# A change to a kernel

A Trainium2 kernel in raw Bass. Each change is traced through the code before it is run; then its result is given, and at the end why.

## The inputs

From the reference program:

~~~python
D_MODEL = 1024
BATCH = 1
SEQ = 512
DEPTH = 2
DEC_BATCH = 1
DEC_SEQ = 32
PAST_LEN = 128
CHUNK = 64
N_EVEN = (DEPTH + 1) // 2
N_ODD = DEPTH // 2
ALPHA = (2 * DEPTH) ** 0.25
BETA = (8 * DEPTH) ** -0.25
LN_EPS = 1e-5
D_MIX = D_MODEL
GLA_HEADS = 4
GLA_DV = D_MIX // 2 // GLA_HEADS
GLA_DK = GLA_DV // 2
GLA_GATE_RANK = 16
GLA_GATE_TAU = 16.0
POOL_GROUPS = 4
POOL_WIDTH = D_MIX // 2
POOL_CH = POOL_WIDTH // POOL_GROUPS
POOL_WINDOWS = (2, 4, 8, 16)
POOL_HIST = 15
D_IN_EVEN = 2 * GLA_HEADS * GLA_DK + 2 * GLA_HEADS * GLA_DV + GLA_GATE_RANK + POOL_WIDTH
MLA_HEADS = 8
MLA_NOPE = 64
MLA_ROPE = 32
MLA_V = 64
MLA_Q_RANK = 256
MLA_KV_RANK = 128
ROPE_THETA = 10000.0
ATTN_Q_BLOCK = 128
MLA_SCALE = (MLA_NOPE + MLA_ROPE) ** -0.5
GMLP_GROUPS = 4
GMLP_WIDTH = D_MIX - MLA_HEADS * MLA_V
GMLP_CH = GMLP_WIDTH // GMLP_GROUPS
GMLP_CHUNK = 128
D_IN_ODD = MLA_Q_RANK + MLA_KV_RANK + MLA_ROPE + 2 * GMLP_WIDTH
N_GROUPS = 4
EXPERTS_PER_GROUP = 8
TOP_K = 2
~~~

The reference program's inputs, by name, type and shape:

~~~text
x_prompt: float32 [1, 512, 1024]
x_sample: float32 [1, 32, 1024]
state_gla: float32 [1, 1, 4, 64, 128]
state_pool: float32 [1, 1, 15, 512]
cache_mla_ckv: float32 [1, 1, 128, 128]
cache_mla_kpe: float32 [1, 1, 128, 32]
w_in_even: float32 [1, 1024, 2064]
w_gate_up: float32 [1, 16, 256]
b_gate: float32 [1, 256]
gla_norm_g: float32 [1, 128]
pool_w: float32 [1, 4, 128, 128]
pool_scale: float32 [1, 512]
w_out_even: float32 [1, 1024, 1024]
w_in_odd: float32 [1, 1024, 1440]
mla_q_norm_g: float32 [1, 256]
mla_w_uq: float32 [1, 256, 768]
mla_kv_norm_g: float32 [1, 128]
mla_w_uk: float32 [1, 128, 512]
mla_w_uv: float32 [1, 128, 512]
gmlp_norm_g: float32 [1, 512]
gmlp_norm_b: float32 [1, 512]
gmlp_ws: float32 [1, 4, 128, 128]
gmlp_bs: float32 [1, 4, 128]
w_out_odd: float32 [1, 1024, 1024]
ln_mix_g: float32 [2, 1024]
ln_mix_b: float32 [2, 1024]
router_group_w: float32 [2, 1024, 4]
router_group_b: float32 [2, 4]
router_expert_w: float32 [2, 1024, 32]
router_expert_b: float32 [2, 32]
expert_w1: float32 [2, 32, 1024, 256]
expert_w3: float32 [2, 32, 1024, 256]
expert_w2: float32 [2, 32, 256, 1024]
ln_ffn_g: float32 [2, 1024]
ln_ffn_b: float32 [2, 1024]
~~~

## The kernel

This version passes the check below. Parts that the changes do not touch are left out, as marked.

~~~python
import concourse.bass as bass
from concourse import mybir
from contextlib import ExitStack
import numpy as np
F32 = mybir.dt.float32
I32 = mybir.dt.int32
U32 = mybir.dt.uint32
ALU = mybir.AluOpType
ACT = mybir.ActivationFunctionType
AX = mybir.AxisListType
P = 128
DM = 1024
KT = DM // P
SEQ, DEC, PAST = 512, 32, 128
TOK = SEQ + DEC
ROWS = [128, 128, 128, 128, 32]
NT = len(ROWS)
# ... lines 18 to 35 left out
GH, GK, GV, GR = 4, 64, 128, 16
# ... lines 37 to 40 left out
def constant_table():
# ... lines 42 to 58 left out
    for w in (2, 4, 8, 16):
# ... lines 60 to 63 left out
        before = (i[:, None] - P) > (i[None, :] - w)
        put(c, f"before{w}", before / w)
        put(c, f"history{w}", ((np.arange(15)[:, None] - 15) > (np.arange(DEC)[None, :] - w)) / w)
    put(c, "causal", ((i[:, None] <= i[None, :]) & (chunk[:, None] == chunk[None, :])) * 1.0)
    inv = (10000.0 ** (-np.arange(16, dtype=np.float32) * 2.0 / 32)).astype(np.float32)
    pos = np.concatenate([np.arange(SEQ), PAST + np.arange(DEC)])
# ... lines 70 to 94 left out
class Stage(ExitStack):
# ... lines 96 to 98 left out
    def sb(self, name, shape, dt=F32):
        return self.enter_context(self.nc.sbuf_tensor(self.prefix + name, shape, dt))
    def sem(self, name):
        self.sems.append(self.nc.alloc_semaphore(self.prefix + "s_" + name))
        return self.sems[-1]
# ... lines 104 to 111 left out
        self.sem, self.n = sem, 0
# ... lines 113 to 116 left out
class Norm:
    def __init__(self, nc, sb, sem, name, ring=2, by_act=False):
# ... lines 119 to 156 left out
    def scalar(self, act, t, n, src=None):
        A, i = self.nc.scalar, t % self.ring
        act.wait_ge(self.var, t + 1)
        A.activation(self.rstd[0:n, i:i + 1], self.ve[0:n, i:i + 1], ACT.Sqrt).then_inc(self.root, 1)
        if self.by_act and t < NT - 1:
            act.wait_ge(self.root, t + 1)
            A.activation(self.shift[0:n, i:i + 1], self.neg[0:n, i:i + 1], ACT.Copy, scale=self.rstd[0:n, i:i + 1]).then_inc(self.shifted, 1)
# ... lines 164 to 183 left out
        self.S, self.layer, self.more = S, layer, None
# ... lines 185 to 209 left out
class Logits:
    FIRST = 2 * (Weights.W13 + Weights.W2)
    def __init__(self, nc, S, W, order, banks):
        self.nc, self.S, self.W, self.order, self.banks = nc, S, W, order, banks
# ... lines 214 to 232 left out
    def turn(self, pe, i):
        t = self.order[i]
        n = ROWS[t]
        for h in range(2):
# ... lines 237 to 239 left out
            for q in range(4):
                k = 4 * h + q
                mm = self.nc.tensor.transpose(self.S.bank[self.banks[m % 4]][:, q * P:q * P + n], self.S.x_tok[0:n, t, k * P:(k + 1) * P], self.S.ident("ident")[0:n, 0:n])
            mm.then_inc(self.turned, 1)
    def copy(self, act, i):
        n = ROWS[self.order[i]]
        for h in range(2):
# ... lines 247 to 250 left out
            self.nc.scalar.activation(self.ring[:, i % 2, 4 * h:4 * h + 4, 0:n], self.S.bank[self.banks[m % 4]][:].rearrange("p (k n) -> p k n", k=4)[:, :, 0:n],
                                      ACT.Copy).then_inc(self.copied, 1)
# ... lines 253 to 262 left out
def out_products(T, lower, upper, t, catT, wo, rows):
    n = ROWS[t]
    if t < 4:
        for h, bank in enumerate((lower, upper)):
            for k in rows:
                mm = T.matmul(bank[0:n, :], catT[:, k, 0:n], wo[:, k, h * HALF:(h + 1) * HALF], start=(k == 4), stop=(k == 3))
    else:
        for k in rows:
            for q in range(4):
                mm = T.matmul(lower[DEC * q:DEC * (q + 1), 0:256], catT[:, k, 0:n], wo[:, k, q * 256:(q + 1) * 256], start=(k == 4), stop=(k == 3))
    return mm
def residual(V, lower, upper, t, x_tok, s):
    n = ROWS[t]
    parts = [(lower[0:n, :], HALF), (upper[0:n, :], HALF)] if t < 4 else [(lower[DEC * q:DEC * (q + 1), 0:256], 256) for q in range(4)]
    for i, (y, width) in enumerate(parts):
        cols = slice(i * width, (i + 1) * width)
        ins = V.scalar_tensor_tensor(s[0:n, cols], x_tok[0:n, t, cols], ALPHA, y, ALU.mult, ALU.add)
# ... lines 280 to 309 left out
def out_half(T, lower, upper, t, catT, wo, rows):
    n = ROWS[t]
    if t < 4:
        for h, bank in enumerate((lower, upper)):
            for k in rows:
                mm = T.matmul(bank[0:n, :], catT[:, k, 0:n], wo[:, k, h * HALF:(h + 1) * HALF], start=(k == 4), stop=(k == 3))
    else:
        for k in rows:
            for q in range(4):
                mm = T.matmul(lower[DEC * q:DEC * (q + 1), 0:256], catT[:, k, 0:n], wo[:, k, q * 256:(q + 1) * 256], start=(k == 4), stop=(k == 3))
    return mm
def even_mixer(nc, S, W):
    bank, x_tok, ident = S.bank, S.x_tok, S.ident("ident")
    QK = 2 * GH * GK
    VW = GH * GV
    COLS = [0, QK, QK + VW, QK + 2 * VW + GR]
    GCOL = QK + 2 * VW
    ORDER = [0, 4, 1, 2, 3]
    PLACE = [ORDER.index(t) for t in range(NT)]
    NCH = [1 if t == 4 else 2 for t in ORDER]
    CDONE = [sum(NCH[:j]) for j in range(NT + 1)]
    OUT_BANKS = [(2, 3), (0, 1), (2, 3), (0, 1), (2, 3)]
    R = W.logits = Logits(nc, S, W, ORDERS[0], [0, 1, 4, 5])
    with Stage(nc, "m0_") as ctx:
        sb, sem = ctx.sb, ctx.sem
        C = Constants(nc, ctx, S, "even", "m0_const")
        w = [S.shared[:, c * KT * 512:(c + 1) * KT * 512].rearrange("p (k n) -> p k n", k=KT) for c in range(4)]
        wg = sb("wg", [P, KT, 32])
        wo = sb("wo", [P, KT, DM])
        xT = sb("xT", [P, KT, TOK])
        wgu = sb("wgu", [P, GH * GK])
        place_one = sb("place_one", [1, 32])
        one_row = sb("one_row", [1, TOK // 2])
        pw = sb("pw", [P, 4, P])
        pscale = sb("pscale", [P, 4])
        gn = sb("gn", [P, 1])
        state = sb("state", [P, 2, 2, GV])
        state_s = sb("state_s", [P, 2, 2, GV])
        qk = sb("qk", [P, 3, QK])
        v = sb("v", [P, 3, VW])
        r = sb("r", [P, 3, VW])
        xp = sb("xp", [P, 4, 512])
        hist = xp[0:15, 3, :]
        la = sb("la", [P, NT, 256])
        bT = sb("bT", [P, 2, P])
        dm_ = sb("dmid", [P, 2, P])
        de = sb("dend", [P, 2, P])
        e1 = sb("e1", [P, 4, 2, P])
        q1 = sb("q1", [P, 2, 2, P])
        k1, k2 = e1[:, 1, :, :], e1[:, 2, :, :]
        gT = e1[:].rearrange("p a m n -> p (a m n)")[:, 0:TOK]
        q2 = sb("q2", [P, 2, P])
        k2t = sb("k2t", [P, 256])
        sT = sb("sT", [P, GH, P])
        ssq = sb("ssq", [P, GH])
        rs, rh, rq = sb("rs", [P, GH]), sb("rh", [P, GH]), sb("rq", [P, GH])
        co = sb("co", [P, VW])
        er = co
        mixT = sb("mixT", [P, 4, P])
        sq = mixT
# ... lines 370 to 376 stand in the diff
        p_in, in_sb = sem("p_in"), sem("in_sb")
        p_z, a_gate, d_la, p_b, d_d, a_exp, d_q, p_s, d_s = (sem(x) for x in ("p_z", "a_gate", "d_la", "p_b", "d_d", "a_exp", "d_q", "p_s", "d_s"))
        p_k2, a_k2, p_mix, a_mix, p_pool, a_pool = (sem(x) for x in ("p_k2", "a_k2", "p_mix", "a_mix", "p_pool", "a_pool"))
        p_sps, p_oc, d_st, a_sq, a_er, d_o, p_c, a_c = (sem(x) for x in ("p_sps", "p_oc", "d_st", "a_sq", "a_er", "d_o", "p_c", "a_c"))
        p_y, d_y, d_zero, d_gn, d_one = sem("p_y"), sem("d_y"), sem("d_zero"), sem("d_gn"), sem("d_one")
        dch, ach = Chain(sem("d_chain")), Chain(sem("a_chain"))
        block = ctx.enter_context(nc.Block(no_gpsimd_drain=True))
        D = S.d
# ... lines 385 to 396 stand in the diff
            sp.wait_ge(p_in, 4 * NT)
            R.load(sp)
            W.load_first(sp, range(2))
            for j, dst in ((1, S.o["gla_state_sample"]), (4, S.o["gla_state_prompt"])):
                sp.wait_ge(d_st, CDONE[j + 1])
                src = state_s if j == 1 else state
                for h in range(2):
                    sp.dma_start(dst[0, 0].rearrange("(m h) k v -> h k m v", h=2)[h], src[64 * h:64 * h + 64, :, h, :]).then_inc(S.out_done, 16)
            for j, t in enumerate(ORDER):
                sp.wait_ge(ln.done, j + 1)
                n = ROWS[t]
                sp.dma_start(S.x_rows.rearrange("(t h) c -> t (h c)", h=2)[t * P:t * P + n, :], x_tok[0:n, t, :]).then_inc(S.x_stored, 16)
            sp.wait_ge(S.out_done, 64)
        @block.scalar
        def _(act):
# ... lines 412 to 421 stand in the diff
            act.dma_start(gn[:], D["gla_norm_g"][0:1, :].rearrange("o p -> p o")).then_inc(small, 16)
            act.dma_start(hist, D["state_pool"][0, 0]).then_inc(small, 16)
# ... lines 424 to 434 stand in the diff
            ins.then_inc(a_g, 1)
            act.wait_ge(p_z, 1)
            for q in range(2):
                ins = A.activation(la[:, 2 * q:2 * q + 2, :].rearrange("p t n -> p (t n)"), bank[6 + q][:], ACT.Abs)
            alink(ins)
            ins = A.activation(la[0:DEC, 4, :], bank[5][0:DEC, 0:256], ACT.Abs)
            alink(ins)
            A.activation(la[:, 0:4, :], la[:, 0:4, :], ACT.Exp, scale=-1.0)
            alink(A.activation(la[0:DEC, 4, :], la[0:DEC, 4, :], ACT.Exp, scale=-1.0))
            A.activation(la[:, 0:4, :], la[:, 0:4, :], ACT.Ln, bias=1.0)
            A.activation(la[0:DEC, 4, :], la[0:DEC, 4, :], ACT.Ln, bias=1.0).then_inc(a_gate, 1)
            act.dma_start(ln.g[:], D["ln_mix_g"][0:1, :].to_broadcast([P, DM])).then_inc(ln_in, 16)
            act.dma_start(ln.b[:], D["ln_mix_b"][0:1, :].to_broadcast([P, DM])).then_inc(ln_in, 16)
            def evacuate(j, c):
                n = ROWS[ORDER[j]]
                act.wait_ge(p_in, 4 * j + c + 1)
                if j >= 3:
                    if c == 0:
                        act.wait_ge(p_b, j - 2)
                    elif c == 1:
                        act.wait_ge(p_sps, j - 2)
                    elif c == 2:
                        act.wait_ge(d_o, j - 2)
                dst = (qk[0:n, j % 3, :], v[0:n, j % 3, :], r[0:n, j % 3, :], xp[0:n, j % 4, :])[c]
                src = bank[c % 2][0:n, :] if j != 1 else bank[0][DEC * c:DEC * (c + 1), :]
                A.activation(dst, src, ACT.Copy).then_inc(in_sb, 1)
            for j in range(2):
                for c in range(4):
                    evacuate(j, c)
            act.wait_ge(d_gn, 1)
            for j, t in enumerate(ORDER):
                n = ROWS[t]
                ahead = j + 2 if j + 2 < NT else None
                act.wait_ge(d_d, j + 1)
                if j >= 1:
                    act.wait_ge(d_st, CDONE[j])
                    act.wait_ge(p_k2, j)
                A.activation(e1[:, 0, :, 0:n], dm_[:, :, 0:n], ACT.Exp)
                A.activation(e1[:, 1, :, 0:n], dm_[:, :, 0:n], ACT.Exp, scale=-1.0)
                A.activation(e1[:, 2, :, 0:n], de[:, :, 0:n], ACT.Exp)
                A.activation(e1[:, 3, :, 0:n], bT[:, :, 0:n], ACT.Exp).then_inc(a_exp, 1)
                if ahead:
                    evacuate(ahead, 0)
                act.wait_ge(in_sb, 4 * j + 3)
                if j >= 1:
                    act.wait_ge(p_c, j)
                A.activation(er[0:n, :], r[0:n, j % 3, :], ACT.Tanh, scale=0.5).then_inc(a_er, 1)
                act.wait_ge(p_k2, j + 1)
                A.activation(k2t[0:n, :], bank[4][0:n, 0:256], ACT.Copy).then_inc(a_k2, 1)
                if ahead:
                    evacuate(ahead, 1)
                act.wait_ge(p_mix, j + 1)
                if j >= 1:
                    act.wait_ge(a_sq, j)
                A.activation(mixT[:, :, 0:n], bank[6][:].rearrange("p (g n) -> p g n", g=4)[:, :, 0:n], ACT.Copy).then_inc(a_mix, 1)
                if ahead:
                    evacuate(ahead, 2)
                act.wait_ge(p_pool, j + 1)
                for g in range(4):
                    ins = A.activation(cat(j)[:, 4 + g, :], bank[6][:, g * P:g * P + n], ACT.Copy, scale=pscale[:, g:g + 1])
                ins.then_inc(a_pool, 1)
# ... lines 496 to 502 left out
                A.activation(cat(j)[:, 0:4, :], bank[6][:].rearrange("p (g n) -> p g n", g=4)[:, :, 0:n], ACT.Copy, scale=gn[:, 0:1]).then_inc(a_c, 1)
# ... lines 504 to 506 left out
        def _(dve):
# ... lines 508 to 510 left out
            V.memset(wg[:], 0.0).then_inc(d_zero, 1)
            V.memset(wgu[:], 0.0).then_inc(d_zero, 1)
            link(V.memset(place_one[:], 0.0))
            V.memset(place_one[0:1, GR:GR + 1], 1.0)
            V.memset(one_row[:], 1.0).then_inc(d_one, 1)
            V.memset(state[:], 0.0).then_inc(d_zero, 1)
            V.memset(state_s[:], 0.0).then_inc(d_zero, 1)
# ... lines 518 to 523 left out
            V.scalar_tensor_tensor(la[0:DEC, 4, :], bank[5][0:DEC, 0:256], 0.0, la[0:DEC, 4, :], ALU.min, ALU.subtract).then_inc(d_la, 1)
            dve.wait_ge(small, 112)
            V.tensor_scalar(gn[:], gn[:], 0.5, None, ALU.mult).then_inc(d_gn, 1)
            def output(j):
# ... lines 528 to 531 left out
                link(residual(V, lower, upper, t, x_tok, x_tok[:, t, :]))
                dve.sem_inc(d_y, 1)
                ln.statistics(dve, j, n, x_tok[:, t, :])
                if j == 0:
                    dve.wait_ge(ln_in, 32)
                ln.finish(dve, j, n, x_tok[:, t, :], x_tok[:, t, :])
            for j, t in enumerate(ORDER):
                n = ROWS[t]
                nch, w_ = NCH[j], min(64, n)
                st = state if t < 4 else state_s
                dve.wait_ge(p_b, j + 1)
                if j >= 1:
                    dve.wait_ge(a_exp, j)
                link(V.tensor_copy(bT[:, :, 0:n], bank[4][:, 256:512].rearrange("p (m n) -> p m n", m=2)[:, :, 0:n]))
                for m in range(2):
                    b4 = bT[:, m, 0:n].rearrange("p (c i) -> p c i", i=w_)
                    V.tensor_tensor(dm_[:, m, 0:n].rearrange("p (c i) -> p c i", i=w_), b4, b4[:, :, w_ // 2 - 1:w_ // 2].to_broadcast([P, nch, w_]), ALU.subtract)
                    ins = V.tensor_tensor(de[:, m, 0:n].rearrange("p (c i) -> p c i", i=w_), b4[:, :, w_ - 1:w_].to_broadcast([P, nch, w_]), b4, ALU.subtract)
                link(ins)
                V.tensor_scalar(dm_[:, :, 0:n], dm_[:, :, 0:n], 80.0, -80.0, ALU.min, ALU.max).then_inc(d_d, 1)
                dve.wait_ge(a_exp, j + 1)
                z5 = bank[5][:].rearrange("p (m n) -> p m n", m=4)
                if j >= 1:
                    dve.wait_ge(p_oc, CDONE[j])
                for h in range(2):
                    hs = slice(64 * h, 64 * h + 64)
                    V.scalar_tensor_tensor(q1[hs, :, h, 0:n], z5[hs, 0:2, 0:n], GK ** -0.5, e1[hs, 0, :, 0:n], ALU.mult, ALU.mult)
                V.tensor_tensor(k1[:, :, 0:n], z5[:, 2:4, 0:n], e1[:, 1, :, 0:n], ALU.mult)
                V.tensor_tensor(k2[:, :, 0:n], z5[:, 2:4, 0:n], e1[:, 2, :, 0:n], ALU.mult)
                link(V.scalar_tensor_tensor(q2[:, :, 0:n], z5[:, 0:2, 0:n], GK ** -0.5, e1[:, 3, :, 0:n], ALU.mult, ALU.mult))
                dve.sem_inc(d_q, 1)
                dve.wait_ge(p_s, j + 1)
                for h in range(GH):
                    ins = V.copy_predicated(sT[0:n, h, 0:n], C("causal")[0:n, 0:n].bitcast(U32), bank[6][0:n, h * P:h * P + n])
                ins.then_inc(d_s, 1)
                dve.wait_ge(a_er, j + 1)
                link(V.scalar_tensor_tensor(r[0:n, j % 3, :], er[0:n, :], 1.0, r[0:n, j % 3, :], ALU.add, ALU.mult))
                if j >= 3:
                    output(2 * j - 6)
                for c in range(nch):
                    dve.wait_ge(p_sps, j + 1)
                    dve.wait_ge(p_oc, CDONE[j] + c + 1)
                    for m in range(2):
                        for h in range(2):
                            hs = slice(64 * h, 64 * h + 64)
                            ins = V.scalar_tensor_tensor(st[hs, m, h, :], st[hs, m, h, :], e1[hs, 3, m, c * 64 + w_ - 1:c * 64 + w_],
                                                         bank[5 - c][hs, (2 * m + h) * P:(2 * m + h + 1) * P], ALU.mult, ALU.add)
                    link(ins)
                    dve.sem_inc(d_st, 1)
                dve.wait_ge(a_sq, j + 1)
                inverse_root(V, link, rs[0:n, :], rh[0:n, :], rq[0:n, :], ssq[0:n, :])
                for h in range(GH):
                    hs = slice(h * GV, (h + 1) * GV)
                    ins = V.scalar_tensor_tensor(co[0:n, hs], bank[7][0:n, hs], rs[0:n, h:h + 1], r[0:n, j % 3, hs], ALU.mult, ALU.mult)
                ins.then_inc(d_o, 1)
                if j >= 3:
                    output(2 * j - 5)
            output(4)
        @block.gpsimd
        def _(pool):
            for j, dst in ((1, S.o["pool_state_sample"]), (4, S.o["pool_state_prompt"])):
                n = ROWS[ORDER[j]]
                pool.wait_ge(in_sb, 4 * j + 4)
                pool.dma_start(dst[0, 0], xp[n - 15:n, j % 4, :]).then_inc(S.out_pool, 16)
            pool.wait_ge(S.out_pool, 32)
        @block.tensor
        def _(pe):
            T = nc.tensor
# ... lines 600 to 606 stand in the diff
                        pe.wait_ge(a_xT, i - 3)
                    for q in range(4):
                        k = 4 * h + q
                        mm = T.transpose(bank[i % 4][:, q * P:q * P + n], x_tok[0:n, t, k * P:(k + 1) * P], ident[0:n, 0:n])
                    mm.then_inc(p_xT, 1)
            pe.wait_ge(a_xT, 2 * NT)
            pe.wait_ge(g_in, 16)
            pe.wait_ge(d_one, 1)
            for h in range(2):
                for k in range(KT):
                    q = k % 4
                    mm = T.matmul(bank[4 + h][32 * q:32 * q + 32, 0:272], wg[:, k, :], xT[:, k, h * 272:(h + 1) * 272], start=(k < 4), stop=(k >= 4 and q > 0))
                mm = T.matmul(bank[4 + h][0:32, 0:272], place_one[:], one_row[:], start=False, stop=True)
            mm.then_inc(p_g, 1)
            def project(j, c):
                t = ORDER[j]
                n = ROWS[t]
                if j == 0:
                    pe.wait_ge(w_in[c], 16)
                    if c >= 2:
                        pe.wait_ge(in_sb, c - 1)
                if j == 1:
                    pe.wait_ge(in_sb, 3)
                    for k in range(KT):
                        for g in range(4):
                            mm = T.matmul(bank[0][DEC * g:DEC * (g + 1), :], xT[:, k, t * P:t * P + n], w[g][:, k, :], start=(k == 0), stop=(k == KT - 1))
                    mm.then_inc(p_in, 4)
                    return
                if j >= 2:
                    pe.wait_ge(in_sb, max(8, 4 * j + c - 1))
                for k in range(KT):
                    mm = T.matmul(bank[c % 2][0:n, :], xT[:, k, t * P:t * P + n], w[c][:, k, :], start=(k == 0), stop=(k == KT - 1))
                mm.then_inc(p_in, 1)
            def out_pool(j):
                lower, upper = (bank[i] for i in OUT_BANKS[j])
                pe.wait_ge(a_pool, j + 1)
                pe.wait_ge(wo_in, 16)
                if j == 1:
                    pe.wait_ge(in_sb, 4 * NT)
                if j >= 2:
                    pe.wait_ge(d_y, j - 1)
                out_half(T, lower, upper, ORDER[j], cat(j), wo, range(4, 8))
            def out_heads(j):
                lower, upper = (bank[i] for i in OUT_BANKS[j])
                pe.wait_ge(a_c, j + 1)
                out_half(T, lower, upper, ORDER[j], cat(j), wo, range(0, 4)).then_inc(p_y, 1)
            def between(j, i):
                if j + 2 < NT:
                    project(j + 2, i)
                elif j == 3:
                    if i == 0:
                        out_pool(0)
                    elif i == 1:
                        out_heads(0)
                    elif i == 2:
                        out_pool(1)
                        out_heads(1)
                    else:
                        out_pool(2)
                else:
# ... lines 667 to 675 left out
            pe.wait_ge(up_in, 80)
# ... lines 677 to 684 left out
            pe.wait_ge(small, 112)
            for j, t in enumerate(ORDER):
# ... lines 687 to 721 left out
                def carried(c):
                    if j == 0 and c == 0:
                        pe.wait_ge(d_zero, 3)
# ... lines 725 to 732 left out
                for g, win in enumerate((2, 4, 8, 16)):
                    now = C(f"first{win}" if t == 0 else f"window{win}")[0:n, 0:n]
                    parts = [(xp[0:n, j % 4, g * P:(g + 1) * P], now)]
                    if 0 < t < 4:
                        parts.append((xp[:, PLACE[t - 1] % 4, g * P:(g + 1) * P], C(f"before{win}")))
                    elif t == 4:
                        parts.append((hist[:, g * P:(g + 1) * P], C(f"history{win}")[0:15, :]))
# ... lines 740 to 765 left out
def odd_mixer(nc, S, W):
    bank, x_tok, ident, D = S.bank, S.x_tok, S.ident("ident"), S.d
    KEYS = SEQ + PAST + DEC
    FIRST, FW = [0, AW, AW + MW], [AW, MW, MW]
    KPOS = [0, 128, 256, 384, SEQ + PAST]
    with Stage(nc, "m1_") as ctx:
# ... lines 772 to 776 left out
        with Stage(nc, "m1w_") as wc, ExitStack() as inner:
            w = [S.shared[:, KT * FIRST[c]:KT * (FIRST[c] + FW[c])].rearrange("p (k n) -> p k n", k=KT) for c in range(3)]
            at = KT * (FIRST[2] + FW[2])
            xT = S.shared[:, at:at + KT * TOK].rearrange("p (k n) -> p k n", k=KT)
# ... lines 781 to 819 left out
            small, g_zero = sem("small"), sem("g_zero")
# ... lines 821 to 825 left out
            p_k, a_k, p_val, d_val, d_zero = sem("p_k"), sem("a_k"), sem("p_val"), sem("d_val"), sem("d_zero")
# ... lines 827 to 830 left out
            def _(sp):
                win = D["w_in_odd"][0].rearrange("(k p) n -> p k n", p=P)
# ... lines 833 to 837 left out
                def load_w(c):
                    sp.dma_start(w[c], win[:, :, FIRST[c]:FIRST[c] + FW[c]]).then_inc(w_in[c], 16)
# ... lines 840 to 844 left out
                sp.dma_start(fg[:], D["ln_ffn_g"][0:1, :].to_broadcast([P, DM])).then_inc(ln_w, 16)
                sp.dma_start(fb[:], D["ln_ffn_b"][0:1, :].to_broadcast([P, DM])).then_inc(ln_w, 16)
# ... lines 847 to 856 left out
                sp.dma_start(S.o["gmlp_v_sample"][0, 0], gv[0:DEC, (NT - 1) % 2, :]).then_inc(S.out_done, 16)
                sp.wait_ge(S.out_done, S.OUT_ODD)
            @block.scalar
            def _(act):
# ... lines 861 to 863 left out
                act.dma_start(fgT[:], D["ln_ffn_g"][0].rearrange("(k p) -> p k", p=P), allow_slow_non_contiguous=True).then_inc(lnT_w, 16)
                act.dma_start(fbT[:], D["ln_ffn_b"][0].rearrange("(k p) -> p k", p=P), allow_slow_non_contiguous=True).then_inc(lnT_w, 16)
                def turned_z(t):
# ... lines 867 to 870 left out
                    for k in range(KT):
                        ins = A.activation(xT[:, k, t * P:t * P + n], bank[4 + k // 4][:, (k % 4) * P:(k % 4) * P + n], ACT.Identity,
                                           bias=fbT[:, k:k + 1], scale=fgT[:, k:k + 1])
                    ins.then_inc(a_z, 1)
                def evacuate(t, c):
                    n, i = ROWS[t], 3 * t + c
                    act.wait_ge(p_in, i + 1)
                    src = bank[i % 2][0:n, 0:FW[c]] if t < 4 else bank[0][DEC * c:DEC * (c + 1), 0:FW[c]]
                    if c == 0:
# ... lines 880 to 882 left out
                        A.activation(lat[0:n, t % 2, :], src, ACT.Copy).then_inc(in_sb, 1)
# ... lines 884 to 889 left out
                def prompt_keys(pair):
                    act.wait_ge(p_key, pair + 1)
                    for h in range(2):
                        ins = A.activation(kT[0:MN, 2 * pair + h, 0:SEQ], bank[(pair + 1) % 2][MN * h:MN * (h + 1), 0:SEQ], ACT.Copy)
# ... lines 894 to 910 left out
                act.dma_start(ws[:], D["gmlp_ws"][0].rearrange("g t s -> t g s")).then_inc(ws_in, 16)
                act.dma_start(C.tile[:], C.source).then_inc(ws_in, 16)
                act.dma_start(ckvn[:, NT, :], D["cache_mla_ckv"][0, 0]).then_inc(cache_in, 16)
                act.wait_ge(d_zero, 1)
                act.dma_start(kst[:, NT, MN:QW], D["cache_mla_kpe"][0, 0]).then_inc(cache_in, 16)
                for dst, src in ((qg, D["mla_q_norm_g"][0:1, :].to_broadcast([P, QR])), (kg, D["mla_kv_norm_g"][0:1, :].to_broadcast([P, P])),
                                 (vg, D["gmlp_norm_g"][0:1, :].to_broadcast([P, MW])), (vb, D["gmlp_norm_b"][0:1, :].to_broadcast([P, MW])),
                                 (wuq, D["mla_w_uq"][0].rearrange("(k p) n -> p k n", p=P)), (wuk, D["mla_w_uk"][0]), (wuv, D["mla_w_uv"][0]),
                                 (bs, D["gmlp_bs"])):
                    act.dma_start(dst[:], src).then_inc(small, 16)
# ... lines 921 to 925 left out
                for t, n in enumerate(ROWS):
# ... lines 927 to 935 left out
                    A.activation(cqT[:, :, 0:n], bank[3][:, 0:256].rearrange("p (k n) -> p k n", k=2)[:, :, 0:n], ACT.Copy)
                    A.activation(ckvT[:, KPOS[t]:KPOS[t] + n], bank[3][:, 256:256 + n], ACT.Copy).then_inc(a_cqT, 1)
# ... lines 938 to 944 left out
                    for h in range(2):
                        ins = A.activation(qr[0:n, 4 * h:4 * h + 4, :].rearrange("p h d -> p (h d)"), bank[4 + h][0:n, 0:4 * QW], ACT.Copy)
# ... lines 947 to 955 left out
                    for h in range(2):
                        ins = A.activation(qT[0:QW, 4 * h:4 * h + 4, t * P:t * P + n], bank[6 + h][0:QW, :].rearrange("p (h n) -> p h n", h=4)[:, :, 0:n], ACT.Copy)
                    ins.then_inc(a_qT, 1)
                prompt_keys(3)
                for pair in range(4):
                    act.wait_ge(p_k, pair + 1)
                    for h in range(2):
                        ins = A.activation(kT[0:MN, 2 * pair + h, SEQ:KEYS], bank[pair][MN * h:MN * (h + 1), 0:KEYS - SEQ], ACT.Copy)
                    ins.then_inc(a_k, 1)
            @block.vector
            def _(dve):
# ... lines 967 to 970 left out
                dve.sem_inc(d_zero, 1)
                def summed(t):
                    n = ROWS[t]
                    src = x_tok[0:n, t, :]
# ... lines 975 to 992 left out
                dve.wait_ge(small, 128)
# ... lines 994 to 1045 left out
                for i, (slot, rows) in enumerate([(t, P) for t in range(4)] + [(4, PAST), (5, DEC)]):
# ... lines 1047 to 1049 left out
            def _(pool):
# ... lines 1051 to 1054 left out
                pool.wait_ge(small, 128)
                pool.wait_ge(ln_w, 32)
                def tokens(t):
                    n = ROWS[t]
                    pool.wait_ge(p_z, t + 1)
                    G.tensor_tensor(x_tok[0:n, t, :], x_tok[0:n, t, :], fg[0:n, :], ALU.mult).then_inc(g_gain, 1)
                    pool.wait_ge(g_gain, t + 1)
                    G.tensor_tensor(x_tok[0:n, t, :], x_tok[0:n, t, :], fb[0:n, :], ALU.add).then_inc(g_tok, 1)
# ... lines 1063 to 1071 left out
            def _(pe):
                T = nc.tensor
                def project(t, c):
# ... lines 1075 to 1081 left out
                    if t == 4:
                        for k in range(KT):
                            for g in range(3):
                                mm = T.matmul(bank[0][DEC * g:DEC * (g + 1), 0:FW[g]], xT[:, k, t * P:t * P + n], w[g][:, k, :], start=(k == 0), stop=(k == KT - 1))
                        mm.then_inc(p_in, 3)
                        return
                    for k in range(KT):
                        mm = T.matmul(bank[i % 2][0:n, 0:FW[c]], xT[:, k, t * P:t * P + n], w[c][:, k, :], start=(k == 0), stop=(k == KT - 1))
# ... lines 1090 to 1104 left out
                def turn_z(t):
# ... lines 1106 to 1111 left out
                    for k in range(KT):
                        mm = T.transpose(bank[4 + k // 4][:, (k % 4) * P:(k % 4) * P + n], x_tok[0:n, t, k * P:(k + 1) * P], ident[0:n, 0:n])
# ... lines 1114 to 1126 left out
                pe.wait_ge(small, 128)
# ... lines 1128 to 1182 left out
                for i, (at, rows) in enumerate([(0, P), (128, P), (256, P), (384, P), (SEQ, PAST), (SEQ + PAST, DEC)]):
# ... lines 1184 to 1186 left out
        with Stage(nc, "m1a_") as ac:
# ... lines 1188 to 1195 left out
            catS = ab("catS", [P, KT, DEC])
# ... lines 1197 to 1199 left out
            wo_in, ln_in = sem("wo_in"), sem("ln_in")
# ... lines 1201 to 1205 left out
            KB = [[(k, k * P, P) for k in range(t + 1)] for t in range(4)] + [[(4, SEQ, PAST), (5, SEQ + PAST, DEC)]]
# ... lines 1207 to 1210 left out
            def _(sp):
                sp.dma_start(wo[:], D["w_out_odd"][0].rearrange("(k p) n -> p k n", p=P)).then_inc(wo_in, 16)
                sp.dma_start(ln.g[:], D["ln_mix_g"][1:2, :].to_broadcast([P, DM])).then_inc(ln_in, 16)
                sp.dma_start(ln.b[:], D["ln_mix_b"][1:2, :].to_broadcast([P, DM])).then_inc(ln_in, 16)
                R.load(sp)
                W.load_first(sp, range(2))
                for t, n in enumerate(ROWS):
                    sp.wait_ge(ln.done, t + 1)
                    sp.dma_start(S.x_rows.rearrange("(t h) c -> t (h c)", h=2)[t * P:t * P + n, :], x_tok[0:n, t, :]).then_inc(S.x_stored, 16)
            @block.tensor
            def _(pe):
# ... lines 1222 to 1263 left out
                def sample_products(rows):
                    for k in rows:
                        for q in range(4):
                            mm = T.matmul(bank[2][DEC * q:DEC * (q + 1), 0:256], catS[:, k, :], wo[:, k, q * 256:(q + 1) * 256], start=(k == 4), stop=(k == 3))
# ... lines 1268 to 1313 left out
            def _(act):
                A = nc.scalar
                def turned_u(t, source):
# ... lines 1317 to 1321 left out
                    A.activation(cat[:, 4:8, 0:n], bank[source][:].rearrange("p (k n) -> p k n", k=4)[:, :, 0:n], ACT.Copy).then_inc(a_u, 1)
                def turned_att(t, source):
# ... lines 1324 to 1326 left out
                    A.activation(cat[:, 0:4, 0:n], bank[source][:].rearrange("p (k n) -> p k n", k=4)[:, :, 0:n], ACT.Copy).then_inc(a_att, 1)
# ... lines 1328 to 1343 left out
            def _(dve):
# ... lines 1345 to 1357 left out
                def turned(i):
# ... lines 1359 to 1365 left out
                    else:
                        V.tensor_copy(pT[:, i % 4, 0, 0:n], bank[3 + i % 2][:, 0:n])
                        V.tensor_copy(pT[0:DEC, i % 4, 1, 0:n], bank[3 + i % 2][0:DEC, P:P + n]).then_inc(d_pT, 1)
# ... lines 1369 to 1377 left out
                def output(t):
                    lower, upper = (bank[6], bank[7]) if t < 4 else (bank[2], None)
                    dve.wait_ge(p_y, t + 1)
                    link(residual(V, lower, upper, t, x_tok, x_tok[:, t, :]))
                    dve.sem_inc(d_y, 1)
                def normed(t):
                    ln.finish(dve, t, ROWS[t], x_tok[:, t, :], x_tok[:, t, :])
                maximum(0)
                maximum(1)
                for i in range(N_ITEMS):
# ... lines 1388 to 1395 left out
                    if h == 1 and t >= 2:
                        ln.statistics(dve, t - 2, ROWS[t - 2], x_tok[:, t - 2, :])
                    if h == 2 and t >= 2:
                        if t == 2:
                            dve.wait_ge(ln_in, 32)
                        normed(t - 2)
                normalise(NT - 1)
                ln.statistics(dve, NT - 2, P, x_tok[:, NT - 2, :])
                normed(NT - 2)
                output(NT - 1)
                ln.statistics(dve, NT - 1, DEC, x_tok[:, NT - 1, :])
# ... lines 1407 to 1410 left out
def moe(nc, S, W):
    bank, x_tok, ident, gates = S.bank, S.x_tok, S.ident("ident"), S.gates
# ... lines 1413 to 1416 left out
    with Stage(nc, L) as ctx:
# ... lines 1418 to 1426 left out
        with Stage(nc, L) as rc:
# ... lines 1428 to 1516 left out
            def _(act):
# ... lines 1518 to 1523 left out
                for t, n in enumerate(ROWS):
                    nc.scalar.activation(x_tok[0:n, t, :], x_tok[0:n, t, :], ACT.Copy, scale=ALPHA).then_inc(a_res, 1)
                act.wait_ge(a_res, NT)
            @block.vector
            def _(dve):
# ... lines 1529 to 1534 left out
                def choose(first, last):
                    s, c = slice(first, last), last - first
                    dve.wait_ge(R.ready, last)
                    if first <= SAMPLE < last:
                        ins = V.tensor_tensor(lg[0:DEC, SAMPLE, :], R.place(SAMPLE, DEC), bias[0:DEC, :], ALU.add)
# ... lines 1540 to 1638 left out
        with Stage(nc, L) as ec:
# ... lines 1640 to 1778 left out
            def _(act):
                end = act.value_load(meta[0:1, MAXB:MAXB + 1], min_val=NE, max_val=MAXB)
                def x_copy(m, j):
                    act.wait_ge(xT_ps, m + 3)
                    nc.scalar.activation(xTs[:, j, :, :].rearrange("p k n -> p (k n)"), bank[j][:], ACT.Copy).then_inc(xT_sb, 1)
                def upper(m, j):
                    act.wait_ge(h_ps, m + 1)
                    nc.scalar.activation(up[:, j, :], bank[2 + j][SLOTS:P, :], ACT.Copy).then_inc(h_up, 1)
# ... lines 1787 to 1853 left out
def combine(nc, S, layer, turned=None):
    bank, x_tok, ident, gates = S.bank, S.x_tok, S.ident("ident"), S.gates
    with Stage(nc, f"c{layer}_") as cc:
# ... lines 1857 to 1861 left out
        ln_w, summed, first, p_xT, a_xT = cs("ln_w"), cs("summed"), cs("first"), cs("p_xT"), cs("a_xT")
# ... lines 1863 to 1875 left out
        def _(act):
            A = nc.scalar
            def turn(t):
                n = ROWS[t]
                for h in range(2):
                    act.wait_ge(p_xT, 2 * t + h + 1)
                    A.activation(turned[0][:, 4 * h:4 * h + 4, t * P:t * P + n],
                                 bank[(2 * t + h) % 4][:].rearrange("p (k n) -> p k n", k=4)[:, :, 0:n], ACT.Copy).then_inc(a_xT, 1)
            for t, n in enumerate(ROWS):
                A.activation(s[0:n, t, :], x_tok[0:n, t, :], ACT.Copy, scale=ALPHA).then_inc(first, 1)
            for t, n in enumerate(ROWS):
                ln.scalar(act, t, n, s[:, t, :])
                if turned and t >= 1:
                    turn(t - 1)
            if turned:
                turn(NT - 1)
        @block.vector
        def _(dve):
            V = nc.vector
            for t, n in enumerate(ROWS):
                src = s[0:n, t, :]
                dve.wait_ge(y_in[t % 3], 16 * (t // 3 + 1))
                dve.wait_ge(first, t + 1)
                for k in range(2):
                    ln.link(dve, V.scalar_tensor_tensor(src, yin[0:n, t % 3, k, :], gates[0:n, ORDERS[layer].index(t), k:k + 1], src, ALU.mult, ALU.add))
                dve.sem_inc(summed, 1)
                if t == 0:
                    dve.wait_ge(ln_w, 32)
                ln.vector(dve, t, n, s[:, t, :], x_tok[:, t, :])
        @block.gpsimd
        def _(pool):
            pool.wait_ge(ln_w, 32)
            for t, n in enumerate(ROWS):
                ln.pool(pool, t, n, s[:, t, :], x_tok[:, t, :])
            pool.wait_ge(ln.done, NT)
        @block.tensor
        def _(pe):
            if turned:
                for t, n in enumerate(ROWS):
                    pe.wait_ge(ln.done, t + 1)
                    for h in range(2):
                        i = 2 * t + h
                        if i >= 4:
                            pe.wait_ge(a_xT, i - 3)
                        for q in range(4):
                            k = 4 * h + q
                            mm = nc.tensor.transpose(bank[i % 4][:, q * P:q * P + n], x_tok[0:n, t, k * P:(k + 1) * P], ident[0:n, 0:n])
                        mm.then_inc(p_xT, 1)
def combine_last(nc, S, layer):
    bank, x_tok, ident, gates = S.bank, S.x_tok, S.ident("ident"), S.gates
    with Stage(nc, f"c{layer}_") as cc:
        cb, cs = cc.sb, cc.sem
        yin = cb("y", [P, NT, 2, DM])
        out = cb("out", [P, 2, DM])
        weight = cb("weight", [P, 2 * NT, P])
        g, b = cb("ffn_g", [P, DM]), cb("ffn_b", [P, DM])
        st, mv, ve, rstd = cb("st", [P, 2, 12]), cb("mv", [P, 2, 2]), cb("ve", [P, 2]), cb("rstd", [P, 2])
        y_in = [cs(f"y_in{t}") for t in range(NT)]
        ln_w, d_weight, p_sum, d_var, a_root, d_out = cs("ln_w"), cs("d_weight"), cs("p_sum"), cs("d_var"), cs("a_root"), cs("d_out")
        stored = [cs(f"stored{j}") for j in range(2)]
        dch = Chain(cs("d_chain"))
        block = cc.enter_context(nc.Block(no_gpsimd_drain=True))
        @block.sync
        def _(sp):
            for t, n in enumerate(ROWS):
                sp.dma_start(yin[0:n, t, :, :], S.y_pairs[t * P:t * P + n, :, :]).then_inc(y_in[t], 16)
                if t == 0:
                    sp.dma_start(g[:], S.d["ln_ffn_g"][layer:layer + 1, :].to_broadcast([P, DM])).then_inc(ln_w, 16)
                    sp.dma_start(b[:], S.d["ln_ffn_b"][layer:layer + 1, :].to_broadcast([P, DM])).then_inc(ln_w, 16)
            for t, n in enumerate(ROWS):
                sp.wait_ge(d_out, t + 1)
                dst = S.o["y_prompt"][0, t * P:t * P + n, :] if t < 4 else S.o["y_sample"][0, :, :]
                sp.dma_start(dst, out[0:n, t % 2, :]).then_inc(stored[t % 2], 16)
            sp.wait_ge(stored[0], 48)
            sp.wait_ge(stored[1], 32)
        @block.tensor
        def _(pe):
            T = nc.tensor
            def product(t, w, src, start, stop):
                n = ROWS[t]
                for h in range(2):
                    mm = T.matmul(bank[2 * (t % 4) + h][0:n, :], w[0:n, 0:n], src[0:n, h * HALF:(h + 1) * HALF], start=start, stop=stop)
                return mm
            def residual_part(t):
                if t >= 4:
                    pe.wait_ge(d_out, t - 3)
                product(t, ident, x_tok[:, t, :], True, False)
            residual_part(0)
            for t in range(NT):
                pe.wait_ge(d_weight, t + 1)
                pe.wait_ge(y_in[t], 16)
                product(t, weight[:, 2 * t, :], yin[:, t, 0, :], False, False)
                product(t, weight[:, 2 * t + 1, :], yin[:, t, 1, :], False, True).then_inc(p_sum, 1)
                if t + 1 < NT:
                    residual_part(t + 1)
        @block.scalar
        def _(act):
            A = nc.scalar
            for t, n in enumerate(ROWS):
                act.wait_ge(d_var, t + 1)
                if t >= 2:
                    act.wait_ge(d_out, t - 1)
                A.activation(rstd[0:n, t % 2:t % 2 + 1], ve[0:n, t % 2:t % 2 + 1], ACT.Sqrt).then_inc(a_root, 1)
        @block.vector
        def _(dve):
            V = nc.vector
            def link(ins):
                dve.wait_ge(dch.sem, dch.inc(ins))
            for t in range(NT):
                for k in range(2):
                    ins = V.tensor_scalar(weight[:, 2 * t + k, :], ident, gates[:, t, k:k + 1], None, ALU.mult)
                ins.then_inc(d_weight, 1)
            def statistics(t):
                n, j = ROWS[t], t % 2
                dve.wait_ge(p_sum, t + 1)
                for h in range(2):
                    ins = V.bn_stats(st[0:n, j, 6 * h:6 * h + 6], bank[2 * (t % 4) + h][0:n, :])
                link(ins)
                link(V.bn_aggr(mv[0:n, j, :], st[0:n, j, :]))
                if t >= 2:
                    dve.wait_ge(a_root, t - 1)
                link(V.tensor_scalar(ve[0:n, j:j + 1], mv[0:n, j, 1:2], EPS, None, ALU.add))
                V.reciprocal(ve[0:n, j:j + 1], ve[0:n, j:j + 1]).then_inc(d_var, 1)
            def finish(t):
                n, j = ROWS[t], t % 2
                if t == 0:
                    dve.wait_ge(ln_w, 32)
                if t >= 2:
                    dve.wait_ge(stored[j], 16 * (t // 2))
                for h in range(2):
                    hs = slice(h * HALF, (h + 1) * HALF)
                    ins = V.scalar_tensor_tensor(out[0:n, j, hs], bank[2 * (t % 4) + h][0:n, :], mv[0:n, j, 0:1], g[0:n, hs], ALU.subtract, ALU.mult)
                link(ins)
                dve.wait_ge(a_root, t + 1)
                V.scalar_tensor_tensor(out[0:n, j, :], out[0:n, j, :], rstd[0:n, j:j + 1], b[0:n, :], ALU.mult, ALU.add).then_inc(d_out, 1)
            for t in range(NT):
                statistics(t)
                finish(t)
        @block.gpsimd
        def _(pool):
            pool.wait_ge(d_out, NT)
def stream_step(nc, d, o, places):
    with ExitStack() as ctx:
        S = State()
        S.d, S.o, S.places = d, o, places
        S.x_tok = ctx.enter_context(nc.sbuf_tensor("x_tok", [P, NT, DM], F32))
        S.ident = Constants(nc, ctx, S, "all", "ident")
        S.bank = [ctx.enter_context(nc.psum_tensor(f"bank{i}", [P, 512], F32)) for i in range(8)]
        S.shared = ctx.enter_context(nc.sbuf_tensor("shared", [P, max(4 * KT * 512, 2 * (Weights.W13 + Weights.W2) + KT * TOK)], F32))
        S.gates = ctx.enter_context(nc.sbuf_tensor("gates", [P, NT, 2], F32))
        S.out_done = ctx.enter_context(nc.semaphore("out_done"))
        S.x_stored = ctx.enter_context(nc.semaphore("x_stored"))
        S.out_pool = ctx.enter_context(nc.semaphore("out_pool"))
        S.x_rows = nc.dram_tensor("x_rows", [2 * TOK, HALF], F32, kind="Internal").ap()
        S.y_rows = nc.dram_tensor("y_rows", [4 * TOK, HALF], F32, kind="Internal").ap()
        S.y_pairs = S.y_rows.rearrange("(t k h) c -> t k (h c)", k=2, h=2)
        S.OUT_ODD = 16 * (4 + 2 * NT + 1)
        with Weights(nc, S, 0) as W:
            even_mixer(nc, S, W)
# ... lines 2035 to 2046 left out
_OUTS = [("y_prompt", (1, SEQ, DM)), ("y_sample", (1, DEC, DM)),
         ("gla_state_prompt", (1, 1, GH, GK, GV)), ("gla_state_sample", (1, 1, GH, GK, GV)),
         ("pool_state_prompt", (1, 1, 15, 512)), ("pool_state_sample", (1, 1, 15, 512)),
         ("mla_ckv_prompt", (1, 1, SEQ, P)), ("mla_ckv_sample", (1, 1, DEC, P)),
         ("mla_kpe_prompt", (1, 1, SEQ, MR)), ("mla_kpe_sample", (1, 1, DEC, MR)),
         ("gmlp_v_sample", (1, 1, DEC, MW))]
# ... lines 2053 to 2072 left out
~~~

## The check

Each version is built for the chip and then run in the instruction-level simulator with its race detector on. The run must end, and the outputs must be finite and agree with the reference within bounds. A version can fail by a data race, a semaphore race, a deadlock, NaN or inf, wrong values, a read of memory that it has not written, or a refusal by the build. The simulator fills memory that was never written with NaN and refuses most reads of bytes that still belong to an earlier tile.

## Change 1, to the kernel above

~~~diff
--- before.py
+++ after.py
@@ -370,7 +370,7 @@
         ln = RowNorm(nc, sb, sem, "mix", 2)
         def cat(j):
             return xT[:, :, ORDER[j] * P:ORDER[j] * P + ROWS[ORDER[j]]]
-        x_in, c_in, g_in, up_in, small, ln_in = [sem(f"x_in{i}") for i in range(3)], sem("c_in"), sem("g_in"), sem("up_in"), sem("small"), sem("ln_in")
+        x_in, c_in, g_in, up_in, small, ln_in = [sem(f"x_in{i}") for i in range(NT)], sem("c_in"), sem("g_in"), sem("up_in"), sem("small"), sem("ln_in")
         w_in = [sem(f"w_in{c}") for c in range(4)]
         wo_in = sem("wo_in")
         p_xT, a_xT, p_g, a_g = sem("p_xT"), sem("a_xT"), sem("p_g"), sem("a_g")
@@ -385,12 +385,10 @@
         @block.sync
         def _(sp):
             sp.dma_start(S.ident.tile[:], S.ident.source).then_inc(c_in, 16)
-            sp.dma_start(x_tok[:, 0:2, :], D["x_prompt"][0, 0:256, :].rearrange("(t p) d -> p t d", p=P)).then_inc(x_in[0], 16)
-            sp.dma_start(x_tok[:, 2:4, :], D["x_prompt"][0, 256:512, :].rearrange("(t p) d -> p t d", p=P)).then_inc(x_in[1], 16)
-            sp.dma_start(x_tok[0:DEC, 4, :], D["x_sample"][0]).then_inc(x_in[2], 16)
+            for t in range(4):
+                sp.dma_start(x_tok[:, t, :], D["x_prompt"][0, t * P:(t + 1) * P, :]).then_inc(x_in[t], 16)
+            sp.dma_start(x_tok[0:DEC, 4, :], D["x_sample"][0]).then_inc(x_in[4], 16)
             win = D["w_in_even"][0].rearrange("(k p) n -> p k n", p=P)
-            sp.wait_ge(d_zero, 1)
-            sp.dma_start(wg[:, :, 0:GR], win[:, :, GCOL:GCOL + GR]).then_inc(g_in, 16)
             for c in range(4):
                 sp.dma_start(w[c], win[:, :, COLS[c]:COLS[c] + 512]).then_inc(w_in[c], 16)
             sp.dma_start(wo[:], D["w_out_even"][0].rearrange("(k p) n -> p k n", p=P)).then_inc(wo_in, 16)
@@ -412,10 +410,17 @@
             A = nc.scalar
             def alink(ins):
                 act.wait_ge(ach.sem, ach.inc(ins))
+            act.wait_ge(d_zero, 1)
+            act.dma_start(wg[:, :, 0:GR], D["w_in_even"][0].rearrange("(k p) n -> p k n", p=P)[:, :, GCOL:GCOL + GR]).then_inc(g_in, 16)
             act.wait_ge(d_zero, 2)
             for q in range(4):
                 act.dma_start(wgu[32 * q:32 * q + GR, :], D["w_gate_up"][0]).then_inc(up_in, 16)
             act.dma_start(wgu[GR:GR + 1, :], D["b_gate"][0:1, :]).then_inc(up_in, 16)
+            for i in range(2 * NT):
+                t, h = i // 2, i % 2
+                n = ROWS[t]
+                act.wait_ge(p_xT, i + 1)
+                A.activation(xT[:, 4 * h:4 * h + 4, t * P:t * P + n], bank[i % 4][:].rearrange("p (k n) -> p k n", k=4)[:, :, 0:n], ACT.Copy).then_inc(a_xT, 1)
             act.dma_start(C.tile[:], C.source).then_inc(small, 16)
             act.dma_start(pw[:], D["pool_w"][0].rearrange("g c d -> c g d")).then_inc(small, 16)
             act.dma_start(pscale[:], D["pool_scale"]).then_inc(small, 16)
@@ -424,11 +429,6 @@
             act.wait_ge(d_zero, 4)
             for h in range(2):
                 act.dma_start(state_s[64 * h:64 * h + 64, :, h, :], D["state_gla"][0, 0].rearrange("(m h) k v -> h k m v", h=2)[h]).then_inc(small, 16)
-            for i in range(2 * NT):
-                t, h = i // 2, i % 2
-                n = ROWS[t]
-                act.wait_ge(p_xT, i + 1)
-                A.activation(xT[:, 4 * h:4 * h + 4, t * P:t * P + n], bank[i % 4][:].rearrange("p (k n) -> p k n", k=4)[:, :, 0:n], ACT.Copy).then_inc(a_xT, 1)
             act.wait_ge(p_g, 1)
             for h in range(2):
                 ins = A.activation(gT[:, h * 272:(h + 1) * 272], bank[4 + h][:, 0:272], ACT.Copy)
@@ -600,7 +600,7 @@
             pe.wait_ge(c_in, 16)
             for t, n in enumerate(ROWS):
                 if t % 2 == 0:
-                    pe.wait_ge(x_in[t // 2], 16)
+                    pe.wait_ge(x_in[t], 16)
                 for h in range(2):
                     i = 2 * t + h
                     if i >= 4:
~~~

### Trace

1. Hunks in order.
 - Hunk 1: `x_in` grows from 3 semaphores to `NT` = 5.
 - Hunk 2 (sync): two paired prompt loads become four loads, `x_tok[:, t, :]` on `x_in[t]`, and the sample goes to `x_in[4]`. `sp.wait_ge(d_zero, 1)` and the `wg` load leave this queue.
 - Hunk 3 (scalar): `act.wait_ge(d_zero, 1)` and the `wg` load on `g_in` are added. The ten `xT` copies from banks 0 to 3 move ahead of the `small` loads.
 - Hunk 4: the same copies are removed from their old place.
 - Hunk 5 (tensor): the wait under `if t % 2 == 0:` changes from `x_in[t // 2]` to `x_in[t]`.

2. Semaphore list. The comprehension gives x_in[0] to x_in[4]. Writers are t = 0..3 through the loop and index 4 through the sample line. Each receives one increment of 16, so a value of 16 means that one load has landed. Two extra semaphores are small against the 256 on the core, of which some are reserved, though the full count of this kernel is not printed. The new names are all in range.

3. Shapes of the new loads. Destination `x_tok[:, t, :]` is [128, 1024] and source `D["x_prompt"][0, t * P:(t + 1) * P, :]` is [128, 1024], rows 0-127, 128-255, 256-383 and 384-511. The sample is [32, 1024] on both sides. Partition is dim 0 in each. The bytes delivered equal the former ones. Nothing is missing from the data itself.

4. The moved `wg` load. Its destination is `wg[:, :, 0:GR]`, which DVE clears by `V.memset(wg[:], 0.0).then_inc(d_zero, 1)`, the first of the `d_zero` increments printed. The next is on the `wgu` memset. DVE is a strict FIFO, so a value of 1 comes from the `wg` memset. `act.wait_ge(d_zero, 1)` stands directly before the DMA, so write-after-write is ordered. The reader is the gate matmul behind `pe.wait_ge(g_in, 16)`, and this load is the only printed increment of `g_in`. The source view has 16 contiguous floats per run, as before, and the scalar queue may issue a plain copy.

5. Does removing the sync wait on `d_zero` expose anything behind it? The following sync DMAs write `w[c]` in `S.shared`, then `wo`. Neither is among the tensors that the printed memsets write: `wg`, `wgu`, `place_one`, `one_row`, `state`, `state_s`. The wait ordered nothing else printed.

6. The moved `xT` copies. Copy i waits `p_xT >= i + 1` and reads `bank[i % 4]`; PE for i >= 4 waits `a_xT >= i - 3`. For i = 0: PE fills bank 0, `p_xT` = 1, ACT copies, `a_xT` = 1. For i = 4: PE waits `a_xT` >= 1, so bank 0 has been drained, then refills it. For i = 9: PE waits for 6, bank 1 was drained by copy 5. The bank order is preserved.

7. Can the new ACT order stall? ACT now waits for `p_xT` up to 10 before issuing the `small` loads. PE needs `c_in`, the x waits and `a_xT` to produce those, none of which depends on `small`. The `d_zero` waits need DVE memsets, which precede its waits in the printed lines; lines 508 to 510 and 518 to 523 are left out. The `small` count is C, pw, pscale, gn, hist and two `state_s` loads: 7 × 16 = 112, equal to `dve.wait_ge(small, 112)`. PE's own `small` wait comes after the gate products. No cycle appears. The `hist` load writes `xp[0:15, 3, :]`, while the first evacuation into slot 3 is j = 3, later on ACT, so moving the copies earlier leaves that relation unchanged.

8. The PE waits, run by hand with ROWS = [128, 128, 128, 128, 32]:
 - t = 0: `t % 2 == 0`, PE waits `x_in[0]` >= 16, then transposes `x_tok[0:128, 0, ...]` into banks 0 and 1.
 - t = 1: the test is false. No wait on `x_in`. For i = 2 and 3, `i >= 4` is false, so no `a_xT` wait either. PE reads `x_tok[0:128, 1, k * P:(k + 1) * P]` directly.
 - t = 2: PE waits `x_in[2]`, reads tile 2.
 - t = 3: false again. Waits are `a_xT` >= 3 and >= 4 only, then PE reads tile 3.
 - t = 4: PE waits `x_in[4]`.
 Before the change `x_in[0]` covered tiles 0 and 1 in one DMA and `x_in[1]` covered tiles 2 and 3, so the even-only test was enough. Now `x_in[1]` and `x_in[3]` are incremented and no printed wait names them.

9. Does something else order DMA 1 before the t = 1 transposes? Candidates: `c_in` belongs to the identity load; `x_in[0]` belongs to DMA 0; `a_xT` follows PE's own transposes. All loads sit on the sync queue, with tile 1 issued after tile 0. The Trainium skill's DMA page on completion order says that finishing is not FIFO per issuing engine, and that only the full 16, not an intermediate value, means that a DMA's data has all landed. Even by FIFO, completion of DMA 0 would say nothing of the later DMA 1. Likewise for tile 3: `x_in[2]` concerns the load issued before it, and `a_xT` values 3 and 4 come from copies of tile 1. Nothing orders the write of `x_tok[:, 1, :]` with PE's read, nor that of `x_tok[:, 3, :]`.

10. What does the missed order look like in a run? DMA 1 is issued just behind DMA 0, and PE starts on tile 1 after eight short transposes. PE may read bytes not yet landed, filled with NaN, or bytes landed in time. The values depend on timing, while the unordered pair exists on every schedule, and the race detector is on.

11. Later users of tiles 1 and 3, such as the residual on DVE, follow products of `xT` through PE. They come after the transposes and add nothing earlier.

12. Weighing. The relocated `wg` load and the `xT` copies hold through `act.wait_ge(d_zero, 1)` and the `p_xT`/`a_xT` pair. The split loads leave tiles 1 and 3 without any wait because of `if t % 2 == 0:`. The certain fault is the unordered DMA write against the PE read of `x_tok[:, 1, :]`, met first, with tile 3 behind it. A NaN or never-written report is the timing-dependent alternative and ranks below. The forecast is a data race.

Verdict before the run: it fails with a data race (chance of passing: 3 in 100).

### Result

The version failed with a data race.

~~~text
RaceCondition: Single-core race (core 0)
READ(x_tok) without proper synchronization with prior op WRITE(x_tok) that updates m0_s_x_in1 to 16, but this READ only waited on m0_s_x_in1 >= 0. The prior op is SDMA packets on HWDGE queue of SP (qSPDynamicHW) engines 0,1,2,3,4,5,6,7,8,9,10,11,12,13,14,15 (#2 on engine 0).
Prior Instruction I-54 :  SP DMACopy out=[dt.float32@x_tok_set+1024:[[5120, 128], [1, 1024]]] in=[dt.float32@in_x_prompt_set+131072:[[1024, 128], [1, 1024]]] queue=qSPDynamicHW mode=Copy oob_is_err=True cce_op=AluOpType.bypass single_packet=False ant_dge_precooked=True  update:S[m0_s_x_in1]+=16
Current Instruction I-898 :  PE Matmult out=[dt.float32@bank2_set:[[512, 128], [1, 128]]] in=[dt.float32@ident_set:[[128, 128], [1, 128]], dt.float32@x_tok_set+1024:[[5120, 128], [1, 128]]] start_tensor_calc=True stop_tensor_calc=True is_transpose=True tile_size=(128, 128) tile_position=(0, 0) 
~~~

## Trying a fix

Steps 8 and 9 found this fault. The message's write I-54 is the `x_in[1]` load of tile 1, and its read I-898 into bank 2 waited for `m0_s_x_in1` >= 0, none. The repair tried here waits on every `x_in[t]`, which covers tile 3 too.

~~~diff
--- before.py
+++ after.py
@@ -600,6 +600,5 @@
             pe.wait_ge(c_in, 16)
             for t, n in enumerate(ROWS):
-                if t % 2 == 0:
-                    pe.wait_ge(x_in[t], 16)
+                pe.wait_ge(x_in[t], 16)
                 for h in range(2):
                     i = 2 * t + h
~~~

Each of the five loads adds 16 to its own semaphore, and PE now waits for all five before the transposes that read them, so tiles 1 and 3 are ordered. No load depends on PE, so no cycle arises. The remaining risk is a fault hidden behind the first: the reordered scalar queue, or a left-out line that relied on the old order. The `p_xT`, `a_xT` and `d_zero` pairs appear intact, so a pass is likely. Chance of passing: 92 in 100.

The patched version passed the check.

The run confirms that waiting on each tile's own semaphore suffices in the simulator; the patched version was not run on a chip. The patch cures the fault at tiles 1 and 3 with no more order than the reads need, and gives up no part of the change. The printed code shows no other place to mend. The moved `wg` load and `xT` copies ran only within the whole, so no run tested them alone.

## Why change 1 failed

The rule is on the Trainium skill's DMA page: only the full 16, not an intermediate value, means that a DMA's data has all landed, and completion is not FIFO per issuing engine. In the passing kernel one DMA brought tiles 0 and 1 on `x_in[0]`, and another brought tiles 2 and 3 on `x_in[1]`, so waiting at even t covered both. The change gave each tile its own load and semaphore but kept the wait at even t, so PE read tiles 1 and 3 with no wait for their loads. A chip would be exposed too, since PE could transpose bytes that have not landed; not run.

The trace in hindsight. The forecast was right, and by the true cause. Step 8 decided it, running the `if t % 2 == 0:` test for each tile, and step 9 ruled out `c_in`, `x_in[0]` and `a_xT` as substitutes; both hold. Step 7 left DVE's unprinted lines open and step 11 touched on a residual whose wait is left out; neither carries the verdict. The message settles the missing wait for tile 1. The race at tile 3 follows from the code and was not reported by a run, since the patched version waits for both tiles. Its pass shows that the moved `wg` load and copies raised no fault in the simulator beside the other hunks.

To carry over. When one DMA with one semaphore is split into several with their own semaphores, run the consumer's wait condition for each index and confirm that every new semaphore is waited on before its tile is read.
